# A change to a kernel

A Trainium2 kernel in raw Bass for eight cores. Each change is traced through the code before it is run; then its result is given, and at the end why.

## The inputs

From the reference program:

~~~python
D_MODEL = 1024
BATCH = 8
SEQ = 2048
DEPTH = 2
RET_HEADS = 4
RET_DK = D_MODEL // RET_HEADS
RET_DV = 2 * RET_DK
RET_CHUNK = 128
ROPE_BASE = 10000.0
HGRN_HEADS = 8
HGRN_DK = D_MODEL // HGRN_HEADS
HGRN_DV = D_MODEL // HGRN_HEADS
HGRN_CHUNK = 64
LB_FLOOR = 1e-30
FNET_GROUPS = 4
FNET_WIDTH = D_MODEL
FNET_GROUP_DIM = FNET_WIDTH // FNET_GROUPS
D_FF = 2816
CONV_W = 3
N_BRANCH = 3
EPS = 1e-6
RET_QK_W = RET_HEADS * RET_DK
RET_V_W = RET_HEADS * RET_DV
HGRN_K_W = HGRN_HEADS * HGRN_DK
HGRN_V_W = HGRN_HEADS * HGRN_DV
D_IN = 2 * RET_QK_W + 2 * RET_V_W + 3 * HGRN_K_W + 2 * HGRN_V_W + FNET_WIDTH + N_BRANCH * D_MODEL
def setup_inputs(seed: int = 0) -> dict:
    key = jax.random.key(seed)
    ks = jax.random.split(key, 14)
    f32 = jnp.float32
    def nrm(k, shape, fan_in):
        return jax.random.normal(k, shape, f32) * (fan_in ** -0.5)
    x = jax.random.normal(ks[0], (BATCH, SEQ, D_MODEL), f32)
    positions = jnp.tile(jnp.arange(SEQ, dtype=jnp.int32)[None, :], (BATCH, 1))
    norm_w = 1.0 + 0.05 * jax.random.normal(ks[1], (DEPTH, 4, D_MODEL), f32)
    w_in = nrm(ks[2], (DEPTH, D_MODEL, D_IN), D_MODEL)
    hgrn_lb_logits = jax.random.normal(ks[3], (2, DEPTH, HGRN_K_W), f32)
    hgrn_norm_w = 1.0 + 0.05 * jax.random.normal(ks[4], (DEPTH, HGRN_DV), f32)
    w_ret_o = nrm(ks[5], (DEPTH, RET_V_W, D_MODEL), RET_V_W)
    w_hgrn_o = nrm(ks[6], (DEPTH, HGRN_V_W, D_MODEL), HGRN_V_W)
    w_fnet = nrm(ks[7], (DEPTH, FNET_WIDTH, D_MODEL), FNET_WIDTH)
    w_out = nrm(ks[8], (DEPTH, D_MODEL, D_MODEL), D_MODEL)
    w_up = nrm(ks[9], (DEPTH, D_MODEL, 2 * D_FF), D_MODEL)
    conv_w = nrm(ks[10], (DEPTH, CONV_W, 2 * D_FF), CONV_W)
    conv_b = 0.01 * jax.random.normal(ks[11], (DEPTH, 2 * D_FF), f32)
    w_down = nrm(ks[12], (DEPTH, D_FF, D_MODEL), D_FF)
    return {"x": x, "positions": positions, "norm_w": norm_w, "w_in": w_in,
            "hgrn_lb_logits": hgrn_lb_logits, "hgrn_norm_w": hgrn_norm_w,
            "w_ret_o": w_ret_o, "w_hgrn_o": w_hgrn_o, "w_fnet": w_fnet, "w_out": w_out,
            "w_up": w_up, "conv_w": conv_w, "conv_b": conv_b, "w_down": w_down}
~~~

## The kernel

This version passes the check below. Parts that the changes do not touch are left out, as marked.

~~~python
import contextlib
import numpy as np
import concourse.bass as bass
import concourse.mybir as mybir
from concourse.bass_utils import run_bass_kernel_spmd
F32 = mybir.dt.float32
BF16 = mybir.dt.bfloat16
I32 = mybir.dt.int32
AF = mybir.ActivationFunctionType
ALU = mybir.AluOpType
D = 1024
S = 2048
DEPTH = 2
DFF = 2816
DIN = 15360
NT = 16
NG = 4
EPSV = 1e-6
C_RQ, C_RK, C_RV, C_RG, C_HQ, C_HZF, C_HZB, C_HI, C_HG, C_FU, C_GA = 0, 1024, 2048, 4096, 6144, 7168, 8192, 9216, 10240, 11264, 12288
# ... lines 20 to 31 left out
class Steps:
    def __init__(self, sem, known, names):
        self.sem, self.known, self.names, self.n = sem, known, names, 0
    def step(self, *name):
        self.n += 1
        self.names[name] = self.n
        return self.sem, 1
    def here(self, *name):
        self.names[name] = self.n
    def after(self, *name):
        return self.sem, (self.known[name] if self.known else 1)
    def mine(self):
        return self.sem, self.n
class Ring:
    def __init__(self, tiles, sems):
        self.tiles, self.sems, self.k = tiles, sems, 0
    def load(self):
        self.k += 1
        return self.sems[(self.k - 1) % len(self.sems)], 16
    def tile(self, k):
        return self.tiles[k % len(self.tiles)]
    def landed(self, k):
        return self.sems[k % len(self.sems)], 16 * (k // len(self.sems) + 1)
def program(nc, known, names, nlayers):
    dx = nc.dram_tensor("x", [S, D], F32, kind="ExternalInput").ap()
    dpos = nc.dram_tensor("pos", [1, S], I32, kind="ExternalInput").ap()
    dnw = nc.dram_tensor("norm_w", [DEPTH * 4, D], F32, kind="ExternalInput").ap()
    dwin = nc.dram_tensor("w_in", [DEPTH, D, DIN], F32, kind="ExternalInput").ap()
    dwro = nc.dram_tensor("w_ret_o", [DEPTH, 2048, D], F32, kind="ExternalInput").ap()
    dwho = nc.dram_tensor("w_hgrn_o", [DEPTH, D, D], F32, kind="ExternalInput").ap()
    dwfn = nc.dram_tensor("w_fnet", [DEPTH, D, D], F32, kind="ExternalInput").ap()
    dwout = nc.dram_tensor("w_out", [DEPTH, D, D], F32, kind="ExternalInput").ap()
# ... lines 64 to 72 left out
    dout = nc.dram_tensor("out", [S, D], F32, kind="ExternalOutput").ap()
    dxs = nc.dram_tensor("xs", [S, D], F32, kind="Internal").ap()
    es = contextlib.ExitStack()
    def sem(name):
        return es.enter_context(nc.semaphore(name))
    pe = Steps(sem("pe_done"), known and known["pe"], names["pe"])
    act = Steps(sem("act_done"), known and known["act"], names["act"])
    dve = Steps(sem("dve_done"), known and known["dve"], names["dve"])
    def tile(name, off, shape, dt):
        n = 1
        for d in shape:
            n *= d
        assert off % 4 == 0 and SB0 + off + n * (2 if dt == BF16 else 4) <= SB_END, (name, off, shape)
        t = nc.alloc_sbuf_tensor_at(name, [128, n], dt, offset=SB0 + off)[:]
        if len(shape) > 1:
            ax = " ".join("d%d" % i for i in range(len(shape)))
            t = t.rearrange("p (%s) -> p %s" % (ax, ax), **{"d%d" % i: shape[i] for i in range(len(shape) - 1)})
        return t
    class Map:
        def __init__(self, off):
            self.off = off
        def __call__(self, name, shape, dt):
            n = 2 if dt == BF16 else 4
            for d in shape:
                n *= d
            t = tile(name, self.off, shape, dt)
            self.off += (n + 63) // 64 * 64
            return t
    pt = es.enter_context(nc.psum_tensor("pt", [128, 4096], F32))[:]
    ps = [pt[:, b * 512:(b + 1) * 512] for b in range(8)]
# ... lines 103 to 107 left out
    def rows(d):
        return d.rearrange("(t p) d -> p t d", p=128)
# ... lines 110 to 112 left out
    ident = m("ident", [128], BF16)
# ... lines 114 to 116 left out
    epsb = m("epsb", [1], F32)
# ... lines 118 to 123 left out
    XNT_B = 6144
    MRG_B = XNT_B + 32768
    POOL_B = MRG_B + 65536
    xnT = tile("xnT", XNT_B, [8, S], BF16)
    merged = tile("merged", MRG_B, [8, S], F32)
# ... lines 129 to 171 left out
    h_Sbf = [m("h_Sbf%d" % d, [NT, 128], BF16) for d in range(2)]
    h_gate = m("h_gate", [S], BF16)
    h_St = [m("h_St%d" % d, [128], F32) for d in range(2)]
    h_Esc = [m("h_Esc%d" % d, [3, NT], F32) for d in range(2)]
# ... lines 176 to 178 left out
    htmp = m.off
# ... lines 180 to 186 left out
    hend = m.off
    m = Map(htmp)
    h_kTt = [m("h_kTt%d" % d, [NT, 128], BF16) for d in range(2)]
# ... lines 190 to 193 left out
    h_w = Ring([tile("h_w%d" % i, max(hend, m.off) + 2048 * i, [8, 128], BF16) for i in range(8)], [sem("h_w_in%d" % i) for i in range(8)])
    m = Map(POOL_B)
    f_Z = [m("f_Z%d" % q, [4, D], BF16) for q in range(4)]
    f_Zr = m("f_Zr", [D], BF16)
# ... lines 198 to 200 left out
    fa = m.off
    f_fold = [[m("f_fold%d_%d" % (i, q), [512], BF16) for q in range(4)] for i in range(4)]
    f_mid = m("f_mid", [8], BF16)
    fb = m.off
    f_ehi = [m("f_ehi%d" % i, [2052], F32) for i in range(2)]
    f_o = m("f_o", [1028], F32)
# ... lines 207 to 225 stand in the diff
    uend = m.off
    u_raw = [m("u_raw%d" % i, [S + 2], F32) for i in range(2)]
    u_hc = [m("u_hc%d" % i, [S], F32) for i in range(2)]
# ... lines 229 to 236 stand in the diff
    nx_in = Ring(n_xb, [sem("nx_in%d" % i) for i in range(4)])
    pos_in = Ring([r_pi], [sem("pos_in")])
    wqk_in, wv_in, mask_in, wg_in, qd_in = (Ring([None], [sem(n)]) for n in ("wqk_in", "wv_in", "mask_in", "wg_in", "qd_in"))
    cg_in, ftab_in, wfn_in, wout_in, wdn_in = (Ring([None], [sem(n)]) for n in ("cg_in", "ftab_in", "wfn_in", "wout_in", "wdn_in"))
    ox_in = Ring(o_xb, [sem("ox_in%d" % i) for i in range(4)])
    o_st = Ring(o_yb, [sem("o_st%d" % i) for i in range(4)])
    dx_in = Ring(d_xb, [sem("dx_in%d" % i) for i in range(3)])
    d_st = Ring(d_yb, [sem("d_st%d" % i) for i in range(3)])
    def x_of(l):
        return rows(dx) if l == 0 else rows(dxs)
# ... lines 247 to 250 left out
    def norm_sp(e, l, ni):
        w = before_norm(l, ni)
        if w[1] >= 0:
            e.wait_ge(*dve.after("end", *w))
            ring = o_st if ni else d_st
            for i in range(min(len(ring.sems), ring.k)):
                e.wait_ge(*ring.landed(ring.k - 1 - i))
        e.dma_start(out=n_nwb, in_=dnw[l * 4 + ni:l * 4 + ni + 1, :].partition_broadcast(128)).then_inc(*nwb_in.load())
        src = rows(dxs) if ni else x_of(l)
        for t in range(NT):
            if t >= 4:
                e.wait_ge(*dve.after("xn", l, ni, t - 4))
            e.dma_start(out=n_xb[t % 4], in_=src[:, t, :]).then_inc(*nx_in.load())
    def norm_act(e, l, ni):
        w = before_norm(l, ni)
        if w[1] >= 0:
            e.wait_ge(*dve.after("end", *w))
            e.wait_ge(*pe.after("end", *w))
        k0 = nk(l, ni) * NT
        def square(t):
            i = t % 4
            e.wait_ge(*act.mine())
            e.activation(out=n_junk, in_=n_xb[i], func=AF.Square, accum_out=n_sc[:, i, 0:1])._wait_ge(*nx_in.landed(k0 + t)).then_inc(*act.step("sq", l, ni, t))
            e.activation(out=n_sc[:, i, 1:2], in_=n_sc[:, i, 0:1], func=AF.Sqrt, scale=1.0 / D, bias=epsb)._wait_ge(*act.mine()).then_inc(*act.step("ms", l, ni, t))
        square(0)
        square(1)
        for t in range(NT):
            if t + 2 < NT:
                square(t + 2)
            e.activation(out=xnT[:, :, t * 128:(t + 1) * 128], in_=psb, func=AF.Copy)._wait_ge(*pe.after("tr", l, ni, t)).then_inc(*act.step("xnT", l, ni, t))
        act.here("end", "n", l, ni)
    def norm_dve(e, l, ni):
        e.wait_ge(*nwb_in.landed(4 * l + (2 if ni else 0)))
        w = before_norm(l, ni)
        if w[1] >= 0:
            e.wait_ge(*pe.after("end", *w))
            e.wait_ge(*dve.after("end", *w))
        for t in range(NT):
            i = t % 4
            if t >= 4:
                e.wait_ge(*pe.after("tr", l, ni, t - 4))
            e.reciprocal(out=n_sc[:, i, 2:3], in_=n_sc[:, i, 1:2])._wait_ge(*act.after("ms", l, ni, t)).then_inc(*dve.step("rs", l, ni, t))
            e.scalar_tensor_tensor(out=n_xnb[i].rearrange("p a b -> p (a b)"), in0=n_xb[i], scalar=n_sc[:, i, 2:3], in1=n_nwb, op0=ALU.mult, op1=ALU.mult)._wait_ge(*dve.mine()).then_inc(*dve.step("xn", l, ni, t))
        dve.here("end", "n", l, ni)
    def norm_pe(e, l, ni):
        w = before_norm(l, ni)
        if w[1] >= 0:
            e.wait_ge(*act.after("end", *w))
            e.wait_ge(*dve.after("end", *w))
        for t in range(NT):
            if t >= 1:
                e.wait_ge(*act.after("xnT", l, ni, t - 1))
            for c in range(8):
                r = e.transpose(out=psb[:, c, :], in_=n_xnb[t % 4][:, c, :], identity=ident)
                if c == 0:
                    r._wait_ge(*dve.after("xn", l, ni, t))
                if c == 7:
                    r.then_inc(*pe.step("tr", l, ni, t))
    V_PAIRS = (12, 14, 8, 10, 6, 4, 2, 0)
    def keys_of(b):
        return ps[b].bitcast(BF16).rearrange("p (j d) -> p j d", j=4)
    def two(t):
        return t.rearrange("p (a n) -> p a n", a=2)
    def kdec(h, d):
        c0 = P_RKD + h * 8 + d * 4
# ... lines 316 to 321 stand in the diff
                e.wait_ge(*dve.after("qd", l, h - 1, 3))
# ... lines 323 to 329 stand in the diff
            e.dma_start(out=r_wv, in_=wcols(dwin[l], C_RV + h * 512, 512)).then_inc(*wv_in.load())
            e.dma_start(out=r_wq, in_=wcols(dwin[l], C_RQ + h * 256, 256)).then_inc(*wqk_in.load())
            e.dma_start(out=r_wk, in_=wcols(dwin[l], C_RK + h * 256, 256)).then_inc(wqk_in.sems[0], 16)
            if h > 0:
                e.wait_ge(*pe.after("g", l, h - 1, 3, 3))
            e.dma_start(out=r_wg[0], in_=wcols(dwin[l], C_RG + h * 512, 256)).then_inc(*wg_in.load())
            e.dma_start(out=r_wg[1], in_=wcols(dwin[l], C_RG + h * 512 + 256, 256)).then_inc(wg_in.sems[0], 16)
            if h > 0:
                e.wait_ge(*dve.after("pt", l, h - 1, 3, 3))
            e.dma_start(out=r_mask, in_=dmask[h, :, :]).then_inc(*mask_in.load())
        e.wait_ge(*pe.after("v", l, 3, 7))
        for c in range(8):
            if c >= 2:
                e.wait_ge(*pe.after("y", l, c - 2, 3))
            e.dma_start(out=r_wro.tile(8 * l + c), in_=dwro[l].rearrange("(c p) n -> p c n", p=128)[:, :, c * 128:(c + 1) * 128]).then_inc(*r_wro.load())
            e.dma_start(out=r_wga.tile(8 * l + c), in_=wcols(dwin[l], C_GA + c * 128, 128)).then_inc(*r_wga.load())
    def ret_pe(e, l):
        e.wait_ge(*act.after("end", "n", l, 0))
        def values(h, p, b):
            for i in range(2):
                t = V_PAIRS[p] + i
                for k in range(8):
                    r = e.matmul(ps[b + i], lhsT=xnT[:, k, t * 128:(t + 1) * 128], rhs=r_wv[:, k, :], start=k == 0, stop=k == 7)
            r.then_inc(*pe.step("v", l, h, p))
        def project(h, w, b, g, name):
            for dc in range(2):
                for k in range(8):
                    r = e.matmul(ps[b + dc], lhsT=w[:, k, dc * 128:(dc + 1) * 128], rhs=xnT[:, k, g * 512:(g + 1) * 512], start=k == 0, stop=k == 7)
            r.then_inc(*pe.step(name, l, h, g))
        def turn_keys(h, g, b):
            for j in range(4):
                for dc in range(2):
                    t = 4 * g + j
                    r = e.transpose(out=keys_of(b)[:, j, dc * 128:(dc + 1) * 128], in_=r_kT[:, dc, t * 128:(t + 1) * 128], identity=ident)
# ... lines 364 to 376 left out
        for h in range(4):
# ... lines 378 to 408 left out
            for g in range(NG):
                gs = slice(g * 512, (g + 1) * 512)
# ... lines 411 to 450 left out
        for c in range(8):
            e.wait_ge(*r_wga.landed(8 * l + c))
            e.wait_ge(*r_wro.landed(8 * l + c))
            for g in range(NG):
                gs = slice(g * 512, (g + 1) * 512)
# ... lines 456 to 514 left out
    def ret_dve(e, l):
# ... lines 516 to 529 left out
        for h in range(4):
            if h > 0:
                scale_out(h - 1, 3)
            for g in (3, 2, 1, 0):
                gs = slice(g * 512, (g + 1) * 512)
                for i in range(2):
                    dst = (r_qT, r_kT)[i]
# ... lines 537 to 555 left out
            for g in range(NG):
                gs = slice(g * 512, (g + 1) * 512)
# ... lines 558 to 567 left out
                for j in range(4):
                    off = 384 - 128 * j
                    e.tensor_tensor(out=r_PT[j], in0=ps[4 + j], in1=r_mask[:, off:off + 512], op=ALU.mult)._wait_ge(*pe.after("sc", l, h, g, j)).then_inc(*dve.step("pt", l, h, g, j))
# ... lines 571 to 573 left out
        for c in range(8):
            for g in range(NG):
                gs = slice(g * 512, (g + 1) * 512)
# ... lines 577 to 581 left out
    def hgrn_pool(e, l):
# ... lines 583 to 595 left out
        for c in range(8):
            for i in range(2):
# ... lines 598 to 604 left out
                if i == 0:
                    src = dwho[l].rearrange("(h p) n -> p h n", p=128)[:, :, c * 128:(c + 1) * 128]
                else:
                    src = wcols(dwin[l], C_GA + 1024 + c * 128, 128)
                e.dma_start(out=h_w.tile(hk(l, n)), in_=src).then_inc(*h_w.load())
                n += 1
    def hgrn_pe(e, l):
# ... lines 612 to 688 left out
        for c in range(8):
# ... lines 690 to 692 left out
            for g in range(NG):
                gs = slice(g * 512, (g + 1) * 512)
# ... lines 695 to 703 left out
    def hgrn_act(e, l):
# ... lines 705 to 710 left out
        for h in range(8):
            for g in range(NG):
                gs = slice(g * 512, (g + 1) * 512)
# ... lines 714 to 763 left out
    def hgrn_dve(e, l):
# ... lines 765 to 782 left out
        for h in range(8):
            if h > 0:
                e.wait_ge(*pe.after("o", l, h - 1, NT - 1))
            for g in range(NG):
                gs = slice(g * 512, (g + 1) * 512)
# ... lines 788 to 810 left out
            if h > 0:
                e.wait_ge(*act.after("S", l, h - 1, NT - 1, 1))
            for d in range(2):
                e.memset(h_St[d], 0.0).then_inc(*dve.step("hS0", l, h))
            e.wait_ge(*dve.mine())
            for n in range(NT):
                for d in range(2):
                    c = n if d == 0 else NT - 1 - n
                    e.wait_ge(*dve.after("hS", l, h, n - 1, d) if n > 0 else dve.mine())
                    e.scalar_tensor_tensor(out=h_St[d], in0=h_St[d], scalar=h_Esc[d][:, 0, c:c + 1], in1=h_ut[d], op0=ALU.mult, op1=ALU.add)._wait_ge(*act.after("ut", l, h, n, d)).then_inc(*dve.step("hS", l, h, n, d))
            for c in range(NT):
# ... lines 822 to 826 left out
                if c % 4 == 3:
                    g = c // 4
                    gs = slice(g * 512, (g + 1) * 512)
                    e.wait_ge(*dve.mine())
                    e.tensor_tensor(out=h_tq, in0=ps[g % 2], in1=h_rstd, op=ALU.mult)._wait_ge(*act.after("hrstd", l, h, g)).then_inc(*dve.step("htq", l, h, g))
                    e.scalar_tensor_tensor(out=h_hoT[:, h, gs], in0=h_tq, scalar=prm[:, P_HNW + l:P_HNW + l + 1], in1=h_gate[:, gs], op0=ALU.mult, op1=ALU.mult)._wait_ge(*dve.mine()).then_inc(*dve.step("ho", l, h, g))
        for c in range(8):
            for g in range(NG):
                gs = slice(g * 512, (g + 1) * 512)
                e.wait_ge(*dve.mine())
                e.tensor_tensor(out=h_tq, in0=ps[g % 2], in1=h_sgt, op=ALU.mult)._wait_ge(*act.after("hsga", l, c, g)).then_inc(*dve.step("htq2", l, c, g))
                e.tensor_tensor(out=merged[:, c, gs], in0=merged[:, c, gs], in1=h_tq, op=ALU.add)._wait_ge(*dve.mine()).then_inc(*dve.step("hy", l, c, g))
        dve.here("end", "h", l)
    def fft_pool(e, l):
        e.wait_ge(*dve.after("end", "h", l))
        for ct in range(8):
            if ct == 1:
                e.dma_start(out=f_cg, in_=dcg.rearrange("z (c p) n -> p z c n", p=128)).then_inc(*cg_in.load())
            if ct >= 6:
                e.wait_ge(*pe.after("fu", l, ct - 6))
            e.dma_start(out=f_wfu.tile(8 * l + ct), in_=wcols(dwin[l], C_FU + ct * 128, 128)).then_inc(*f_wfu.load())
        for q in range(4):
            e.dma_start(out=f_tab[q], in_=ddft[q].rearrange("(t p) m -> p t m", p=128)).then_inc(ftab_in.sems[0], 16)
        e.dma_start(out=f_row, in_=dfrow[:, :]).then_inc(*ftab_in.load())
        e.wait_ge(*pe.after("fz", l, 3, 3))
# ... lines 852 to 858 stand in the diff
            e.wait_ge(*f_wfu.landed(8 * l + ct))
            for b in (2, 3, 0, 1):
                if ct > 0 and b == 2:
                    e.wait_ge(*act.after("fhi", l, ct - 1))
                elif ct > 0 and b == 0:
                    e.wait_ge(*dve.after("fo", l, ct - 1))
                for k in range(8):
                    r = e.matmul(ps[b], lhsT=f_wfu.tile(8 * l + ct)[:, k, :], rhs=xnT[:, k, b * 512:(b + 1) * 512], start=k == 0, stop=k == 7)
                if b == 3:
                    r.then_inc(*pe.step("fuh", l, ct))
                elif b == 1:
                    r.then_inc(*pe.step("fu", l, ct))
        def fz(G):
            if G == 0:
                e.wait_ge(cg_in.sems[0], 16 * (l + 1))
            for q in range(4):
# ... lines 875 to 877 left out
                for j in range(4):
                    ob = pt[:, (4 + 2 * (q % 2)) * 512 + j * 256:(4 + 2 * (q % 2)) * 512 + (j + 1) * 256]
# ... lines 880 to 888 left out
        for G in range(4):
            for cc in range(2):
                r = e.matmul(pt[0:1, G * 256:(G + 1) * 256], lhsT=f_mid[:, 2 * G + cc:2 * G + cc + 1], rhs=f_cg[:, 0, cc, :], start=cc == 0, stop=cc == 1)
# ... lines 892 to 895 left out
        for c in range(8):
            cs = slice(c * 128, (c + 1) * 128)
            b0 = 4 * (c % 2)
            if c >= 2:
                e.wait_ge(*dve.after("fy", l, c - 2))
# ... lines 901 to 916 left out
        for c in range(8):
            e.wait_ge(*f_wga.landed(8 * l + c))
            for g in range(NG):
                gs = slice(g * 512, (g + 1) * 512)
                b0 = 2 * (g % 4)
                n = c * NG + g
                if n >= 4:
                    e.wait_ge(*dve.after("ft", l, c - 1, g))
                for k in range(8):
                    r = e.matmul(ps[b0], lhsT=f_wga.tile(8 * l + c)[:, k, :], rhs=xnT[:, k, gs], start=k == 0, stop=k == 7)
                r.then_inc(*pe.step("fga", l, c, g))
                for k in range(8):
                    r = e.matmul(ps[b0 + 1], lhsT=f_wfn[:, k, c * 128:(c + 1) * 128], rhs=f_y[:, k, gs], start=k == 0, stop=k == 7)
                r.then_inc(*pe.step("fw", l, c, g))
        pe.here("end", "f", l)
    def fft_act(e, l):
        e.wait_ge(*pe.after("end", "h", l))
        e.wait_ge(*dve.after("fpad", l))
        def fz(G):
            for q in range(4):
                zb = (4 + 2 * (q % 2)) * 512
                e.activation(out=f_Z[q][:, :, G * 256:(G + 1) * 256], in_=pt[:, zb:zb + 1024].rearrange("p (a b) -> p a b", a=4), func=AF.Copy)._wait_ge(*pe.after("fz", l, G, q)).then_inc(*act.step("fz", l, G, q))
        for ct in range(8):
# ... lines 940 to 942 left out
            e.activation(out=f_ehi[ct % 2][:, 1024:2048], in_=pt[:, 1024:2048], func=AF.Copy)._wait_ge(*pe.after("fuh", l, ct)).then_inc(*act.step("fhi", l, ct))
            if ct in (2, 4, 6):
                fz(ct // 2 - 1)
        e.activation(out=f_Zr[0:1, :], in_=pt[0:1, 0:1024], func=AF.Copy)._wait_ge(*pe.after("fzr", l)).then_inc(*act.step("fzr", l))
        fz(3)
        for c in range(8):
# ... lines 949 to 953 left out
            else:
                e.wait_ge(*dve.after("fy", l, c - 1))
            e.activation(out=f_qt, in_=pt[:, (b0 + 2) * 512:(b0 + 4) * 512], func=AF.Copy)._wait_ge(*pe.after("fq", l, c)).then_inc(*act.step("fq", l, c))
            e.activation(out=f_y[:, c, 1024:1025], in_=ps[b0 + 2][:, 0:1], func=AF.Copy).then_inc(*act.step("fy1", l, c))
            e.activation(out=f_y[:, c, 0:1], in_=ps[b0][:, 0:1], func=AF.Copy)._wait_ge(*pe.after("fp", l, c)).then_inc(*act.step("fy0", l, c))
        for c in range(8):
# ... lines 960 to 968 stand in the diff
        e.wait_ge(*pe.after("end", "h", l))
        e.wait_ge(*act.after("end", "h", l))
        e.wait_ge(*dve.after("end", "h", l))
        for i in range(2):
            e.memset(f_ehi[i][:, 2048:2049], 0.0).then_inc(*dve.step("fpad", l))
        e.memset(f_o[:, 1024:1025], 0.0).then_inc(*dve.step("fpad", l))
        e.wait_ge(*dve.mine())
        for ct in range(8):
# ... lines 977 to 979 left out
            if ct > 0:
                e.wait_ge(*dve.mine())
            e.tensor_tensor(out=x[:, 0:1024], in0=pt[:, 0:1024], in1=x[:, 2048:1024:-1], op=ALU.add)._wait_ge(*pe.after("fu", l, ct)).then_inc(*dve.step("fe", l, ct))
            e.tensor_tensor(out=f_o[:, 0:1024], in0=pt[:, 0:1024], in1=x[:, 2048:1024:-1], op=ALU.subtract).then_inc(*dve.step("fo", l, ct))
            if ct >= 4:
                e.wait_ge(*pe.after("fz", l, ct // 2 - 2, 3))
            e.wait_ge(*dve.mine())
            e.tensor_tensor(out=fold[0], in0=x[:, 0:512], in1=x[:, 1024:512:-1], op=ALU.add).then_inc(*dve.step("fold", l, ct, 0))
            e.tensor_tensor(out=fold[1], in0=x[:, 0:512], in1=x[:, 1024:512:-1], op=ALU.subtract).then_inc(*dve.step("fold", l, ct, 1))
            e.tensor_tensor(out=fold[2], in0=f_o[:, 1:513], in1=f_o[:, 1023:511:-1], op=ALU.add).then_inc(*dve.step("fold", l, ct, 2))
            e.tensor_tensor(out=fold[3], in0=f_o[:, 0:512], in1=f_o[:, 1024:512:-1], op=ALU.subtract).then_inc(*dve.step("fold", l, ct, 3))
            e.tensor_copy(out=f_mid[:, ct:ct + 1], in_=x[:, 512:513]).then_inc(*dve.step("fmid", l, ct))
        for c in range(8):
# ... lines 993 to 995 left out
            e.tensor_tensor(out=y[:, 2:1024:2], in0=ps[b0][:, 1:512], in1=f_qt[:, 1:512], op=ALU.subtract).then_inc(*dve.step("fy_", l, c, 0))
            e.tensor_tensor(out=y[:, 2046:1024:-2], in0=ps[b0][:, 1:512], in1=f_qt[:, 1:512], op=ALU.add).then_inc(*dve.step("fy_", l, c, 1))
            e.tensor_tensor(out=y[:, 1:1024:2], in0=ps[b0 + 1], in1=f_qt[:, 512:1024], op=ALU.subtract).then_inc(*dve.step("fy_", l, c, 2))
            e.tensor_tensor(out=y[:, 2047:1024:-2], in0=ps[b0 + 1], in1=f_qt[:, 512:1024], op=ALU.add).then_inc(*dve.step("fy", l, c))
        for c in range(8):
# ... lines 1001 to 1106 stand in the diff
            for i in range(2):
                ch = i * 22 + f
                cw = prm[:, P_CW + (l * 3 + 1) * 44 + ch:P_CW + (l * 3 + 1) * 44 + ch + 1]
                cb = prm[:, P_CB + l * 44 + ch:P_CB + l * 44 + ch + 1]
                if f > 0:
                    e.wait_ge(*dve.after("fa", l, f - 1))
                for g in range(NG):
                    gs = slice(g * 512, (g + 1) * 512)
                    e.activation(out=u_raw[i][:, 1 + g * 512:1 + (g + 1) * 512], in_=ps[i * 4 + g], func=AF.Copy)._wait_ge(*pe.after("up", l, f, i, g)).then_inc(*act.step("raw", l, f, i, g))
# ... lines 1116 to 1136 stand in the diff
                for j in (0, 2):
                    cw = prm[:, P_CW + (l * 3 + j) * 44 + ch:P_CW + (l * 3 + j) * 44 + ch + 1]
                    e.wait_ge(*dve.mine())
# ... lines 1140 to 1183 stand in the diff
    @block.gpsimd
    def _(e):
        for l in range(nlayers):
# ... lines 1187 to 1216 stand in the diff
        e.wait_ge(*cst_in.landed(0))
        for i, t in enumerate((ident, onesb, maskf, maskb)):
            e.tensor_copy(out=t, in_=cst32[:, i * 128:(i + 1) * 128]).then_inc(*dve.step("const"))
# ... lines 1220 to 1231 stand in the diff
def build_program(nlayers=None):
    nlayers = DEPTH_RUN if nlayers is None else nlayers
    known = {"pe": {}, "act": {}, "dve": {}}
    program(bass.Bass("TRN2", target_bir_lowering=False), None, known, nlayers)
    nc = bass.Bass("TRN2", target_bir_lowering=False)
    program(nc, known, {"pe": {}, "act": {}, "dve": {}}, nlayers)
    return nc
def _constants():
# ... lines 1240 to 1265 left out
    dft = (dft / np.sqrt(S)).astype(np.float32)
# ... lines 1267 to 1269 left out
def kernel(x, positions, norm_w, w_in, hgrn_lb_logits, hgrn_norm_w, w_ret_o, w_hgrn_o, w_fnet, w_out,
# ... lines 1271 to 1292 left out
    res = run_bass_kernel_spmd(nc, in_maps, core_ids=list(range(8)))
    return np.stack([np.asarray(r["out"], f32) for r in res.results], axis=0)
~~~

## The check

Each version is built for the chip and then run in the instruction-level simulator with its race detector on. The run must end, and the outputs must be finite and agree with the reference within bounds. A version can fail by a data race, a semaphore race, a deadlock, NaN or inf, wrong values, a read of memory that it has not written, or a refusal by the build. The simulator fills memory that was never written with NaN and refuses most reads of bytes that still belong to an earlier tile. The race detector takes semaphore waits and drains, with what follows from them, as order. Queue order serves between TensorE's matmuls and transposes, except in the row-tile case below; on another engine it does not order a compute instruction's write after an earlier compute instruction's read, whatever the distance. It also counts as data races, when nothing orders them, two engines on one PSUM bank and 32-partition quadrant, reads included; two matmuls from different row tiles of one tiling mode into one bank and quadrant; and two Pool instructions in which different Q7 cores both read or both write the same 16 partitions, the cores being counted from each operand's start partition. A wait on an engine's compute instruction covers its earlier compute instructions. Most reads of SBUF or PSUM bytes last written under another tensor's name are refused, padding included.

## Change 1, to the kernel above

~~~diff
--- before.py
+++ after.py
@@ -207,19 +207,23 @@
     f_wfu = Ring([m("f_wfu%d" % i, [8, 128], BF16) for i in range(6)], [sem("f_wfu_in%d" % i) for i in range(6)])
     m = Map(fb)
     f_y = m("f_y", [8, S], BF16)
+    fq = m.off
     f_qt = m("f_qt", [1024], F32)
     f_wfn = tile("f_wfn", fa, [8, D], BF16)
     m = Map(POOL_B)
-    f_wga = Ring([m("f_wga%d" % i, [8, 128], BF16) for i in range(8)], [sem("f_wga_in%d" % i) for i in range(8)])
-    f_sg = [m("f_sg%d" % i, [512], F32) for i in range(2)]
-    f_tq = [m("f_tq%d" % i, [512], F32) for i in range(2)]
-    m = Map(POOL_B)
+    f_mb = m("f_mb", [8, S], BF16)
+    f_wga = Ring([m("f_wga%d" % i, [8, 128], BF16) for i in range(2)], [sem("f_wga_in%d" % i) for i in range(2)])
+    mwo = m.off
+    f_sg = [tile("f_sg%d" % i, fq + 2048 * i, [512], F32) for i in range(2)]
+    assert mwo + 16384 <= fa
+    m = Map(MRG_B)
     o_nwb = m("o_nwb", [D], F32)
+    o_nw2 = m("o_nw2", [D], F32)
     o_xb = [m("o_xb%d" % i, [D], F32) for i in range(4)]
     o_yb = [m("o_yb%d" % i, [D], F32) for i in range(4)]
+    o_xnb = [m("o_xnb%d" % i, [8, 128], BF16) for i in range(2)]
     o_sc = m("o_sc", [4, 8], F32)
-    o_mb = [m("o_mb%d" % i, [8, 128], BF16) for i in range(2)]
-    o_w = m("o_w", [8, D], BF16)
+    o_w = tile("o_w", mwo, [8, D], BF16)
     u_actT = tile("u_actT", MRG_B, [22, S], BF16)
     m = Map(MRG_B + 22 * S * 2)
     u_wdn = m("u_wdn", [22, D], BF16)
@@ -229,8 +233,10 @@
     u_w = Ring([m("u_w%d" % i, [8, 128], BF16) for i in range(2)], [sem("u_w_in%d" % i) for i in range(2)])
     m = Map(uend)
     d_nwb = m("d_nwb", [D], F32)
+    d_nw2 = m("d_nw2", [D], F32)
     d_xb = [m("d_xb%d" % i, [D], F32) for i in range(3)]
     d_yb = [m("d_yb%d" % i, [D], F32) for i in range(3)]
+    d_xnb = [m("d_xnb%d" % i, [8, 128], BF16) for i in range(2)]
     d_sc = m("d_sc", [3, 8], F32)
     cst_in, prm_in = Ring([cst32], [sem("cst_in")]), Ring([prm], [sem("prm_in")])
     nwb_in = Ring([None], [sem("nwb_in")])
@@ -316,6 +322,9 @@
         return prm[:, c0:c0 + 4].rearrange("p (j o) -> p j o", o=1).broadcast_to([128, 4, 256])
     def ret_sp(e, l):
         e.wait_ge(*dve.after("end", "n", l, 0))
+        if l > 0:
+            for i in range(3):
+                e.wait_ge(*d_st.landed(d_st.k - 1 - i))
         e.dma_start(out=r_pi, in_=dpos[0:1, :].partition_broadcast(128)).then_inc(*pos_in.load())
         for h in range(4):
             if h > 0:
@@ -323,7 +332,9 @@
             e.dma_start(out=r_qd, in_=drqd[h:h + 1, :].partition_broadcast(128)).then_inc(*qd_in.load())
     def ret_pool(e, l):
         if l > 0:
-            e.wait_ge(*dve.after("xn", l, 0, 0))
+            e.wait_ge(*pe.after("end", "u", l - 1))
+            for i in range(3):
+                e.wait_ge(*d_st.landed(NT * l - 1 - i))
         for h in range(4):
             if h > 0:
                 e.wait_ge(*pe.after("v", l, h - 1, 7))
@@ -852,7 +863,11 @@
         e.dma_start(out=f_wfn, in_=dwfn[l].rearrange("(c p) n -> p c n", p=128)).then_inc(*wfn_in.load())
         e.wait_ge(*pe.after("fp", l, 7))
         for c in range(8):
+            if c >= 2:
+                e.wait_ge(*pe.after("fga", l, c - 2, 3))
             e.dma_start(out=f_wga.tile(8 * l + c), in_=wcols(dwin[l], C_GA + 2048 + c * 128, 128)).then_inc(*f_wga.load())
+            if c == 1:
+                mix_pool(e, l)
     def fft_pe(e, l):
         e.wait_ge(*dve.after("end", "h", l))
         def fu(ct):
@@ -960,9 +975,9 @@
             for g in range(NG):
                 n = c * NG + g
                 if n >= 2:
-                    e.wait_ge(*dve.after("ft", l, (n - 2) // 4, (n - 2) % 4))
+                    e.wait_ge(*dve.after("fm", l, (n - 2) // 4, (n - 2) % 4))
                 elif n == 0:
-                    e.wait_ge(*pe.after("fp", l, 7))
+                    e.wait_ge(*dve.after("fy", l, 7))
                 e.activation(out=f_sg[n % 2], in_=ps[2 * (g % 4)], func=AF.Sigmoid)._wait_ge(*pe.after("fga", l, c, g)).then_inc(*act.step("fsg", l, c, g))
         act.here("end", "f", l)
     def fft_dve(e, l):
@@ -1001,106 +1016,154 @@
             for g in range(NG):
                 gs = slice(g * 512, (g + 1) * 512)
                 n = c * NG + g
-                if n >= 2:
-                    e.wait_ge(*dve.after("fm", l, (n - 2) // 4, (n - 2) % 4))
                 e.wait_ge(*act.after("fsg", l, c, g))
-                e.tensor_tensor(out=f_tq[n % 2], in0=ps[2 * (g % 4) + 1], in1=f_sg[n % 2], op=ALU.mult)._wait_ge(*pe.after("fw", l, c, g)).then_inc(*dve.step("ft", l, c, g))
-                e.tensor_tensor(out=merged[:, c, gs], in0=merged[:, c, gs], in1=f_tq[n % 2], op=ALU.add)._wait_ge(*dve.mine()).then_inc(*dve.step("fm", l, c, g))
+                e.tensor_tensor(out=f_sg[n % 2], in0=ps[2 * (g % 4) + 1], in1=f_sg[n % 2], op=ALU.mult)._wait_ge(*pe.after("fw", l, c, g)).then_inc(*dve.step("ft", l, c, g))
+                e.tensor_tensor(out=f_mb[:, c, gs], in0=merged[:, c, gs], in1=f_sg[n % 2], op=ALU.add)._wait_ge(*dve.mine()).then_inc(*dve.step("fm", l, c, g))
         dve.here("end", "f", l)
+    def follows(kind, l):
+        if kind == "o":
+            return (l, 2)
+        return (l + 1, 0) if l + 1 < nlayers else None
+    def resid_tiles(kind):
+        return (o_xb, o_yb, o_sc, o_nwb, o_nw2, o_xnb, ox_in, o_st) if kind == "o" else (d_xb, d_yb, d_sc, d_nwb, d_nw2, d_xnb, dx_in, d_st)
+    def resid_sp(e, kind, l):
+        xb, yb, sc, nwb, nw2, xnb, x_in, st = resid_tiles(kind)
+        nb = len(xb)
+        e.wait_ge(*(dve.after("end", "f", l) if kind == "o" else dve.after("fa", l, 21)))
+        nr = l * 4 + (1 if kind == "o" else 3)
+        e.dma_start(out=nwb, in_=dnw[nr:nr + 1, :].partition_broadcast(128)).then_inc(*nwb_in.load())
+        if follows(kind, l):
+            nr = follows(kind, l)[0] * 4 + follows(kind, l)[1]
+            e.dma_start(out=nw2, in_=dnw[nr:nr + 1, :].partition_broadcast(128)).then_inc(*nwb_in.load())
+        src = x_of(l) if kind == "o" else rows(dxs)
+        dst = rows(dout) if kind == "u" and l == nlayers - 1 else rows(dxs)
+        for t in range(NT + 2):
+            if t < NT:
+                if t >= nb:
+                    e.wait_ge(*dve.after("res", kind, l, t - nb))
+                if kind == "u":
+                    e.wait_ge(*o_st.landed(NT * l + t))
+                e.dma_start(out=xb[t % nb], in_=src[:, t, :]).then_inc(*x_in.load())
+            if t >= 2:
+                e.wait_ge(*dve.after("res", kind, l, t - 2))
+                e.dma_start(out=dst[:, t - 2, :], in_=yb[(t - 2) % nb]).then_inc(*st.load())
+    def resid_pe(e, kind, l, product):
+        nxt = follows(kind, l)
+        def turn(t):
+            tb = ps[6 + t % 2].bitcast(BF16).rearrange("p (a b) -> p a b", a=8)
+            if t >= 2:
+                e.wait_ge(*act.after("xnT", *nxt, t - 2))
+            e.wait_ge(*dve.after("xn", *nxt, t))
+            for c in range(8):
+                r = e.transpose(out=tb[:, c, :], in_=resid_tiles(kind)[5][t % 2][:, c, :], identity=ident)
+            r.then_inc(*pe.step("tr", *nxt, t))
+        for t in range(NT):
+            if t >= 3:
+                e.wait_ge(*dve.after("rn", kind, l, t - 3))
+            product(t, 2 * (t % 3)).then_inc(*pe.step("pr", kind, l, t))
+            if nxt and t >= 2:
+                turn(t - 2)
+        if nxt:
+            turn(NT - 2)
+            turn(NT - 1)
+        pe.here("end", kind, l)
+    def resid_act(e, kind, l):
+        xb, yb, sc, nwb, nw2, xnb, x_in, st = resid_tiles(kind)
+        nb = len(yb)
+        nxt = follows(kind, l)
+        for t in range(NT + 2):
+            if t < NT:
+                i = t % nb
+                if t >= nb:
+                    e.wait_ge(*st.landed(NT * l + t - nb))
+                    if nxt:
+                        e.wait_ge(*dve.after("xn", *nxt, t - nb))
+                b = 2 * (t % 3)
+                e.activation(out=yb[i], in_=pt[:, b * 512:(b + 2) * 512], func=AF.Square, accum_out=sc[:, i, 0:1])._wait_ge(*pe.after("pr", kind, l, t)).then_inc(*act.step("q", kind, l, t))
+                e.activation(out=sc[:, i, 1:2], in_=sc[:, i, 0:1], func=AF.Sqrt, scale=1.0 / D, bias=epsb)._wait_ge(*act.mine()).then_inc(*act.step("ms", kind, l, t))
+            if nxt and 1 <= t <= NT:
+                i = (t - 1) % nb
+                if t >= 3:
+                    e.wait_ge(*pe.after("tr", *nxt, t - 3))
+                e.activation(out=xnb[(t - 1) % 2].rearrange("p a b -> p (a b)"), in_=yb[i], func=AF.Square, accum_out=sc[:, i, 3:4])._wait_ge(*dve.after("res", kind, l, t - 1)).then_inc(*act.step("q2", kind, l, t - 1))
+                e.activation(out=sc[:, i, 4:5], in_=sc[:, i, 3:4], func=AF.Sqrt, scale=1.0 / D, bias=epsb)._wait_ge(*act.mine()).then_inc(*act.step("ms2", kind, l, t - 1))
+            if nxt and t >= 2:
+                tb = ps[6 + t % 2].bitcast(BF16).rearrange("p (a b) -> p a b", a=8)
+                e.activation(out=xnT[:, :, (t - 2) * 128:(t - 1) * 128], in_=tb, func=AF.Copy)._wait_ge(*pe.after("tr", *nxt, t - 2)).then_inc(*act.step("xnT", *nxt, t - 2))
+        if nxt:
+            act.here("end", "n", *nxt)
+        act.here("end", kind, l)
+    def resid_dve(e, kind, l):
+        xb, yb, sc, nwb, nw2, xnb, x_in, st = resid_tiles(kind)
+        nb = len(yb)
+        nxt = follows(kind, l)
+        e.wait_ge(*nwb_in.landed(4 * l + (2 if kind == "o" else 4 if nxt else 3)))
+        for t in range(NT + 1):
+            if t < NT:
+                i = t % nb
+                b = 2 * (t % 3)
+                e.reciprocal(out=sc[:, i, 2:3], in_=sc[:, i, 1:2])._wait_ge(*act.after("ms", kind, l, t)).then_inc(*dve.step("rs", kind, l, t))
+                e.wait_ge(*x_in.landed(NT * l + t))
+                e.scalar_tensor_tensor(out=yb[i], in0=pt[:, b * 512:(b + 2) * 512], scalar=sc[:, i, 2:3], in1=nwb, op0=ALU.mult, op1=ALU.mult)._wait_ge(*dve.mine()).then_inc(*dve.step("rn", kind, l, t))
+                e.tensor_tensor(out=yb[i], in0=yb[i], in1=xb[i], op=ALU.add)._wait_ge(*dve.mine()).then_inc(*dve.step("res", kind, l, t))
+            if nxt and t >= 1:
+                i = (t - 1) % nb
+                e.reciprocal(out=sc[:, i, 5:6], in_=sc[:, i, 4:5])._wait_ge(*act.after("ms2", kind, l, t - 1)).then_inc(*dve.step("rs2", kind, l, t - 1))
+                e.scalar_tensor_tensor(out=xnb[(t - 1) % 2].rearrange("p a b -> p (a b)"), in0=yb[i], scalar=sc[:, i, 5:6], in1=nw2, op0=ALU.mult, op1=ALU.mult)._wait_ge(*dve.mine()).then_inc(*dve.step("xn", *nxt, t - 1))
+        if nxt:
+            dve.here("end", "n", *nxt)
+        dve.here("end", kind, l)
+    def mix_pool(e, l):
+        e.wait_ge(*pe.after("fp", l, 7))
+        e.dma_start(out=o_w, in_=dwout[l].rearrange("(c p) n -> p c n", p=128)).then_inc(*wout_in.load())
     def mix_sp(e, l):
-        e.wait_ge(*dve.after("end", "f", l))
-        e.dma_start(out=o_nwb, in_=dnw[l * 4 + 1:l * 4 + 2, :].partition_broadcast(128)).then_inc(*nwb_in.load())
-        for t in range(NT):
-            i = t % 4
-            if t >= 4:
-                e.wait_ge(*dve.after("o_res", l, t - 4))
-            e.dma_start(out=o_xb[i], in_=x_of(l)[:, t, :]).then_inc(*ox_in.load())
-            if t >= 2:
-                e.wait_ge(*dve.after("o_res", l, t - 2))
-                e.dma_start(out=rows(dxs)[:, t - 2, :], in_=o_yb[(t - 2) % 4]).then_inc(*o_st.load())
-        for t in (NT - 2, NT - 1):
-            e.wait_ge(*dve.after("o_res", l, t))
-            e.dma_start(out=rows(dxs)[:, t, :], in_=o_yb[t % 4]).then_inc(*o_st.load())
-    def mix_pool(e, l):
-        e.wait_ge(*dve.after("end", "f", l))
-        e.dma_start(out=o_w, in_=dwout[l].rearrange("(c p) n -> p c n", p=128)).then_inc(*wout_in.load())
+        resid_sp(e, "o", l)
     def mix_pe(e, l):
         e.wait_ge(*dve.after("end", "f", l))
         e.wait_ge(*wout_in.landed(l))
-        for t in range(NT):
-            e.wait_ge(*act.after("mb", l, t))
-            if t >= 2:
-                e.wait_ge(*dve.after("o_n1", l, t - 2))
+        def product(t, b):
             for hh in range(2):
                 for c in range(8):
-                    r = e.matmul(ps[(t % 2) * 2 + hh], lhsT=o_mb[t % 2][:, c, :], rhs=o_w[:, c, hh * 512:(hh + 1) * 512], start=c == 0, stop=c == 7)
-            r.then_inc(*pe.step("wo", l, t))
-        pe.here("end", "o", l)
+                    r = e.matmul(ps[b + hh], lhsT=f_mb[:, c, t * 128:(t + 1) * 128], rhs=o_w[:, c, hh * 512:(hh + 1) * 512], start=c == 0, stop=c == 7)
+            return r
+        resid_pe(e, "o", l, product)
     def mix_act(e, l):
         e.wait_ge(*dve.after("end", "f", l))
-        def narrow(t):
-            if t >= 2:
-                e.wait_ge(*pe.after("wo", l, t - 2))
-            e.activation(out=o_mb[t % 2], in_=merged[:, :, t * 128:(t + 1) * 128], func=AF.Copy).then_inc(*act.step("mb", l, t))
-        narrow(0)
-        for t in range(NT):
-            if t + 1 < NT:
-                narrow(t + 1)
-            i = t % 4
-            if t >= 4:
-                e.wait_ge(*o_st.landed(NT * l + t - 4))
-            e.wait_ge(*act.mine())
-            e.activation(out=o_yb[i][:, 0:512], in_=ps[(t % 2) * 2], func=AF.Square, accum_out=o_sc[:, i, 0:1])._wait_ge(*pe.after("wo", l, t)).then_inc(*act.step("o_q0", l, t))
-            e.activation(out=o_yb[i][:, 512:1024], in_=ps[(t % 2) * 2 + 1], func=AF.Square, accum_out=o_sc[:, i, 1:2]).then_inc(*act.step("o_q1", l, t))
-            e.activation(out=o_sc[:, i, 3:4], in_=o_sc[:, i, 2:3], func=AF.Sqrt, scale=1.0 / D, bias=epsb)._wait_ge(*dve.after("o_ss", l, t)).then_inc(*act.step("o_ms", l, t))
-        act.here("end", "o", l)
+        e.wait_ge(*pe.after("end", "f", l))
+        resid_act(e, "o", l)
     def mix_dve(e, l):
-        e.wait_ge(*nwb_in.landed(4 * l + 1))
-        for t in range(NT):
-            i = t % 4
-            if t >= 4:
-                e.wait_ge(*dve.after("o_res", l, t - 4))
-            e.tensor_tensor(out=o_sc[:, i, 2:3], in0=o_sc[:, i, 0:1], in1=o_sc[:, i, 1:2], op=ALU.add)._wait_ge(*act.after("o_q1", l, t)).then_inc(*dve.step("o_ss", l, t))
-            e.reciprocal(out=o_sc[:, i, 4:5], in_=o_sc[:, i, 3:4])._wait_ge(*act.after("o_ms", l, t)).then_inc(*dve.step("o_rs", l, t))
-            e.wait_ge(*dve.mine())
-            for hh in range(2):
-                hs = slice(hh * 512, (hh + 1) * 512)
-                e.scalar_tensor_tensor(out=o_yb[i][:, hs], in0=ps[(t % 2) * 2 + hh], scalar=o_sc[:, i, 4:5], in1=o_nwb[:, hs], op0=ALU.mult, op1=ALU.mult).then_inc(*dve.step("o_n%d" % hh, l, t))
-            e.wait_ge(*dve.mine())
-            e.tensor_tensor(out=o_yb[i], in0=o_yb[i], in1=o_xb[i], op=ALU.add)._wait_ge(*ox_in.landed(NT * l + t)).then_inc(*dve.step("o_res", l, t))
-        dve.here("end", "o", l)
+        resid_dve(e, "o", l)
     def ffn_pool(e, l):
-        e.wait_ge(*act.after("end", "n", l, 2))
-        e.wait_ge(*dve.after("end", "n", l, 2))
+        e.wait_ge(*dve.after("end", "f", l))
         for f in range(22):
             for i in range(2):
                 if f >= 1:
                     e.wait_ge(*pe.after("up", l, f - 1, i, 3))
                 e.dma_start(out=u_w.tile(i), in_=wcols(dwup[l], i * DFF + f * 128, 128)).then_inc(*u_w.load())
-            if f == 0:
+            if f == 1:
+                e.wait_ge(*pe.after("end", "o", l))
                 e.dma_start(out=u_wdn, in_=dwdn[l].rearrange("(f p) n -> p f n", p=128)).then_inc(*wdn_in.load())
     def ffn_pe(e, l):
-        e.wait_ge(*act.after("end", "n", l, 2))
         for f in range(22):
             for i in range(2):
                 e.wait_ge(*u_w.landed(44 * l + 2 * f + i))
                 for g in range(NG):
                     if f >= 1:
                         e.wait_ge(*act.after("hc", l, f - 1, i, g))
+                    elif i == 0:
+                        e.wait_ge(*act.after("xnT", l, 2, 4 * g + 3))
                     for k in range(8):
                         r = e.matmul(ps[i * 4 + g], lhsT=u_w.tile(i)[:, k, :], rhs=xnT[:, k, g * 512:(g + 1) * 512], start=k == 0, stop=k == 7)
                     r.then_inc(*pe.step("up", l, f, i, g))
         e.wait_ge(*act.after("hc", l, 21, 1, 3))
         e.wait_ge(*dve.after("fa", l, 21))
         e.wait_ge(*wdn_in.landed(l))
-        for t in range(NT):
-            if t >= 2:
-                e.wait_ge(*dve.after("d_n1", l, t - 2))
+        def product(t, b):
             for hh in range(2):
                 for f in range(22):
-                    r = e.matmul(ps[(t % 2) * 2 + hh], lhsT=u_actT[:, f, t * 128:(t + 1) * 128], rhs=u_wdn[:, f, hh * 512:(hh + 1) * 512], start=f == 0, stop=f == 21)
-            r.then_inc(*pe.step("dn", l, t))
-        pe.here("end", "u", l)
+                    r = e.matmul(ps[b + hh], lhsT=u_actT[:, f, t * 128:(t + 1) * 128], rhs=u_wdn[:, f, hh * 512:(hh + 1) * 512], start=f == 0, stop=f == 21)
+            return r
+        resid_pe(e, "u", l, product)
     def ffn_act(e, l):
         e.wait_ge(*dve.after("pad", l))
         for f in range(22):
@@ -1116,21 +1179,16 @@
                     e.activation(out=u_hc[i][:, gs], in_=ps[i * 4 + g], func=AF.Identity, scale=cw, bias=cb).then_inc(*act.step("hc", l, f, i, g))
             e.activation(out=u_hc[0], in_=u_hc[0], func=AF.Gelu_apprx_tanh)._wait_ge(*dve.after("conv", l, f, 0, 1)).then_inc(*act.step("gelu", l, f))
         e.wait_ge(*dve.after("fa", l, 21))
-        for t in range(NT):
-            i = t % 3
-            if t >= 3:
-                e.wait_ge(*d_st.landed(NT * l + t - 3))
-            e.wait_ge(*act.mine())
-            e.activation(out=d_yb[i][:, 0:512], in_=ps[(t % 2) * 2], func=AF.Square, accum_out=d_sc[:, i, 0:1])._wait_ge(*pe.after("dn", l, t)).then_inc(*act.step("d_q0", l, t))
-            e.activation(out=d_yb[i][:, 512:1024], in_=ps[(t % 2) * 2 + 1], func=AF.Square, accum_out=d_sc[:, i, 1:2]).then_inc(*act.step("d_q1", l, t))
-            e.activation(out=d_sc[:, i, 3:4], in_=d_sc[:, i, 2:3], func=AF.Sqrt, scale=1.0 / D, bias=epsb)._wait_ge(*dve.after("d_ss", l, t)).then_inc(*act.step("d_ms", l, t))
-        act.here("end", "u", l)
+        resid_act(e, "u", l)
     def ffn_dve(e, l):
-        e.wait_ge(*pe.after("tr", l, 2, 15))
+        e.wait_ge(*pe.after("end", "o", l))
+        e.wait_ge(*pe.after("end", "f", l))
         for i in range(2):
             e.memset(u_raw[i][:, 0:1], 0.0).then_inc(*dve.step("pad", l))
             e.memset(u_raw[i][:, S + 1:S + 2], 0.0).then_inc(*dve.step("pad", l))
         e.wait_ge(*dve.mine())
+        for j in range(4):
+            e.wait_ge(*o_st.landed(NT * l + 12 + j))
         for f in range(22):
             for i in range(2):
                 ch = i * 22 + f
@@ -1140,44 +1198,19 @@
                     e.scalar_tensor_tensor(out=u_hc[i], in0=u_raw[i][:, j:j + S], scalar=cw, in1=u_hc[i], op0=ALU.mult, op1=ALU.add)._wait_ge(*act.after("hc", l, f, i, 3)).then_inc(*dve.step("conv", l, f, i, j // 2))
             e.wait_ge(*dve.mine())
             e.tensor_tensor(out=u_actT[:, f, :], in0=u_hc[0], in1=u_hc[1], op=ALU.mult)._wait_ge(*act.after("gelu", l, f)).then_inc(*dve.step("fa", l, f))
-        e.wait_ge(*nwb_in.landed(4 * l + 3))
-        for t in range(NT):
-            i = t % 3
-            if t >= 3:
-                e.wait_ge(*dve.after("d_res", l, t - 3))
-            e.tensor_tensor(out=d_sc[:, i, 2:3], in0=d_sc[:, i, 0:1], in1=d_sc[:, i, 1:2], op=ALU.add)._wait_ge(*act.after("d_q1", l, t)).then_inc(*dve.step("d_ss", l, t))
-            e.reciprocal(out=d_sc[:, i, 4:5], in_=d_sc[:, i, 3:4])._wait_ge(*act.after("d_ms", l, t)).then_inc(*dve.step("d_rs", l, t))
-            e.wait_ge(*dve.mine())
-            for hh in range(2):
-                hs = slice(hh * 512, (hh + 1) * 512)
-                e.scalar_tensor_tensor(out=d_yb[i][:, hs], in0=ps[(t % 2) * 2 + hh], scalar=d_sc[:, i, 4:5], in1=d_nwb[:, hs], op0=ALU.mult, op1=ALU.mult).then_inc(*dve.step("d_n%d" % hh, l, t))
-            e.wait_ge(*dve.mine())
-            e.tensor_tensor(out=d_yb[i], in0=d_yb[i], in1=d_xb[i], op=ALU.add)._wait_ge(*dx_in.landed(NT * l + t)).then_inc(*dve.step("d_res", l, t))
-        dve.here("end", "u", l)
+        resid_dve(e, "u", l)
     def ffn_sp(e, l):
-        dst = rows(dout if l == nlayers - 1 else dxs)
-        e.wait_ge(*dve.after("fa", l, 21))
-        e.dma_start(out=d_nwb, in_=dnw[l * 4 + 3:l * 4 + 4, :].partition_broadcast(128)).then_inc(*nwb_in.load())
-        for t in range(NT):
-            if t >= 3:
-                e.wait_ge(*dve.after("d_res", l, t - 3))
-            e.dma_start(out=d_xb[t % 3], in_=rows(dxs)[:, t, :]).then_inc(*dx_in.load())
-            if t >= 2:
-                e.wait_ge(*dve.after("d_res", l, t - 2))
-                e.dma_start(out=dst[:, t - 2, :], in_=d_yb[(t - 2) % 3]).then_inc(*d_st.load())
-        for t in (NT - 2, NT - 1):
-            e.wait_ge(*dve.after("d_res", l, t))
-            e.dma_start(out=dst[:, t, :], in_=d_yb[t % 3]).then_inc(*d_st.load())
+        resid_sp(e, "u", l)
     block = es.enter_context(nc.Block())
     @block.sync
     def _(e):
         e.dma_start(out=cst32, in_=dcst[:, :]).then_inc(*cst_in.load())
         e.dma_start(out=prm, in_=dprm[:, :]).then_inc(*prm_in.load())
         for l in range(nlayers):
-            norm_sp(e, l, 0)
+            if l == 0:
+                norm_sp(e, l, 0)
             ret_sp(e, l)
             mix_sp(e, l)
-            norm_sp(e, l, 2)
             ffn_sp(e, l)
         for i in range(3):
             e.wait_ge(*d_st.landed(d_st.k - 1 - i))
@@ -1187,30 +1220,29 @@
             ret_pool(e, l)
             hgrn_pool(e, l)
             fft_pool(e, l)
-            mix_pool(e, l)
             ffn_pool(e, l)
     @block.tensor
     def _(e):
         e.wait_ge(*dve.after("consts"))
         for l in range(nlayers):
-            norm_pe(e, l, 0)
+            if l == 0:
+                norm_pe(e, l, 0)
             ret_pe(e, l)
             hgrn_pe(e, l)
             fft_pe(e, l)
             mix_pe(e, l)
-            norm_pe(e, l, 2)
             ffn_pe(e, l)
     @block.scalar
     def _(e):
         e.wait_ge(*dve.after("consts"))
         e.wait_ge(*prm_in.landed(0))
         for l in range(nlayers):
-            norm_act(e, l, 0)
+            if l == 0:
+                norm_act(e, l, 0)
             ret_act(e, l)
             hgrn_act(e, l)
             fft_act(e, l)
             mix_act(e, l)
-            norm_act(e, l, 2)
             ffn_act(e, l)
     @block.vector
     def _(e):
@@ -1220,12 +1252,12 @@
         e.memset(epsb, EPSV).then_inc(*dve.step("consts"))
         e.wait_ge(*prm_in.landed(0))
         for l in range(nlayers):
-            norm_dve(e, l, 0)
+            if l == 0:
+                norm_dve(e, l, 0)
             ret_dve(e, l)
             hgrn_dve(e, l)
             fft_dve(e, l)
             mix_dve(e, l)
-            norm_dve(e, l, 2)
             ffn_dve(e, l)
     es.close()
 DEPTH_RUN = DEPTH
~~~

### Trace

1. Hunks in order.
 - Layout: `f_mb` at POOL_B, `f_wga` cut to 2 slots, `o_w` moved to `mwo`, `f_sg` aliased on `f_qt`, o tiles moved to MRG_B, new `nw2`/`xnb` for o and d.
 - `ret_sp`/`ret_pool`: waits for layer l > 0.
 - `fft_pool`: `f_wga` throttle, `mix_pool` at c == 1.
 - `fft_act`/`fft_dve`: gate in place, bf16 merge into `f_mb`.
 - New `resid_*`: projection, residual and next norm, banks 0-5 and 6-7.
 - `ffn_*`: gates altered. The blocks run the separate norm only at l == 0.

2. Space. `f_mb` is 32768 B and `f_wga` 4096, so `mwo` = POOL_B+36864 and `o_w` ends at +53248. Is that at most `fa`? `f_Z` is 32768 and `f_Zr` 2048. Four 512x512 bf16 tables are likely 16384 and `f_cg` 2048, already 53248 before `f_row`. The sizes of lines 198-200 are left out, so this sum is an inference; on it the assert holds. For the d tiles from `uend`: 8192 + 12288 + 12288 + 4096 + 128 = 36992. `u_raw` + `u_hc` + `u_w` is 16512 + 16384 + 4096 = 36992. The end does not move.

3. `nwb_in` counts, one semaphore. Loads: norm0 0, o 1, o_nw2 2, d 3, d_nw2 4, then layer 1: 5, 6, 7. Waits: o uses 4l+2 (2, 6); u uses 4l+4 = 4, then 4l+3 = 7 with no follower. Can a later load fill a wait early? Load 3 is gated on `dve.after("fa", l, 21)`, which DVE reaches after its own wait on 2, and load 5 on a later "end f". Each wait needs every issued load in full.

4. FFT tail. `f_wga` slot c%2 is reloaded after `fga` c-2, g=3, and PE waited `landed(8*l + c-2)` before that; 8l is even, so slot and semaphore agree. `f_sg` overlays `f_qt`: n=0 waits `dve.after("fy", l, 7)`, the last reader. n>=2 waits `fm` n-2, the last reader of the slot, since `ft` works in place and `fm` waits `dve.mine()`. `f_mb` covers `f_Z`: `fm` follows `fsg`, which follows `fy` 7, then `fy0`, then `fp` 7. `o_w` over the tables waits `pe.after("fp", l, 7)`. Whether Q matmuls precede `fp` is in left-out lines, though ACT takes "fq" before "fp". Nothing printed contradicts it.

5. mix entry. o tiles take 8192+32768+4096+128 = 45184 B over `merged`. SP, ACT and PE wait `dve end f`, whose count covers the last `fm`. `xnT` is rewritten by ACT; its last readers are `fga`, and ACT waits `pe end f`. Banks 0-7 were last read by `fsg`/`ft`, both behind `end f`.

6. Loop by hand, kind o, nb=4.
 - t=0: PE writes banks 0,1; ACT squares into `yb[0]`; DVE waits `ms`, then `rn`, `res`.
 - t=1: ACT `q2` 0 waits `res` 0; DVE `xn` 0 waits `ms2` 0.
 - t=2: PE runs `turn(0)` into bank 6.
 - t=3: product reuses banks 0,1 after `rn` 0, itself behind ACT's `q` 0.
 - t=8: ACT waits `o_st` 4 and `xn` 4; `q2` 7 waits `tr` 5, same parity of `xnb`.
 - t=16: ACT does `q2` 15 and `xnT` 14; t=17 does `xnT` 15, bank 7.
 PSUM: a 2 KiB bank holds 1024 bf16, so [8,128] fits; pairs 0-5 are disjoint from 6-7. Two-bank reads cover 1024 fp32.

7. Is there a cycle? PE at t needs `rn` t-3, then `xn` t-2. `xn` t-2 comes in DVE iteration t-1 and needs ACT's `q2` t-2 in iteration t-1, which needs `pr` t-1 and `tr` t-4. Every index is already issued. SP iteration t stores t-2 after `res` t-2, and load t needs only `res` t-nb. ACT's wait on store t-3 (d) is met by SP iteration t-1. No cycle.

8. Same-engine hazards. ACT rewriting `sc[:, i, 0:1]` after its earlier `ms` read is ordered by `xn` t-nb, or by `d_st` t-3 in the last layer, since that store follows `res`, `rn`, `rs` and `ms`. DVE rewriting `sc` columns 2 and 5 follows ACT steps that already waited for the earlier `xn`. `yb` rewriting waits both the store and `xn`. `xnb` is filled first as junk by ACT, then by DVE after `ms2`, under the same name.

9. FFN entry. `up` f=0 writes ps[0] after only `xnT` 3: is `rn` 15 (bank 0) still reading? `turn(15)` earlier on PE waited `xn` 15, behind `rn` 15. Banks 6-7 under i=1 come after i=0, g=3 waited `xnT` 15. `u_w` loads early after `dve end f`; it lies where `f_sg`/`f_y` end, both dead then because `ft` waited `fw`. `u_wdn` waits `pe end o`, covering `f_mb` and `o_w`. `u_raw` pads wait `pe end o`. `u_actT` over the o tiles waits `o_st` 12-15; stores 0-11 were awaited by ACT before `q` 4-15.

10. u tail. `d_xnb` at +32768 covers `u_w`'s bytes; its first write follows `pr` 0, after all `up`. xs row t is read after `o_st.landed(NT*l + t)`, and stored after `res` t. Semaphore index (16l+t)%3 and tile t%3 differ in layer 1, but ring load and `landed` use the same counter.

11. Layer boundary. `ret_pool` waits `pe end u` and stores 13-15. `ret_sp` waits `dve end n` and the stores, which also orders layer 1's xs reads. Is anything still reading? `xn` 15 implies `tr` 13, so PE `tr` 14 and 15 may still be reading `d_xnb` when `r_pi` is loaded. `d_xnb` is at POOL_B+102400..106496. The places of `r_pi`, `r_qd` and the first DVE rope writes are left out, so this remains open. ACT itself is safe, having waited `tr` 15, and `ret_pe` waits `act end n`, freeing banks 6-7.

12. New operands. VectorE takes one PSUM input in `rn` and `ft`; all tiles start at partition 0; GpSimd only issues DMAs. The Trainium skill's PSUM page allows VectorE at most one PSUM tensor input, which is kept. Zero regions cause no trouble: each product bank runs one group at a time.

13. Forecast. No printed line shows a fault. The riskiest access that closes is `up` f=0 on bank 0, closed by `turn(15)`'s wait on `xn` 15. The remaining doubt is a data race at the layer boundary on `d_xnb`, which depends on unseen offsets. A pass is the likelier result.

Verdict before the run: it passes the check (chance of passing: 69 in 100).

### Result

The version passed the check. It also gave the right result on a Trainium2 chip.

## Why change 1 passed

A near version failed with a data race:

~~~text
RaceCondition: Single-core race (core 0)
WRITE(u_w0_215) without proper synchronization with prior op READ(f_sg0_193) which is DVE instruction #1777, but this WRITE is only synchronized with DVE instructions through #1770. The current op is SDMA packets on SWDGE queue 0 (qPoolDynamic) engines 0,1,2,3,4,5,6,7,8,9,10,11,12,13,14,15 (#120 on engine 0).
Prior Instruction I-34620 : DVE TensorTensor wait:S[dve_done]>=1776 out=[dt.bfloat16@f_mb_190_set+15360:[[16384, 128], [1, 512]]] in=[dt.float32@merged_53_set+15360:[[16384, 128], [1, 512]], dt.float32@f_sg0_193_set:[[512, 128], [1, 512]]] op=AluOpType.add  update:S[dve_done]++1
[cut]
~~~

From that version to this one:

~~~diff
--- before.py
+++ after.py
@@ -1135,5 +1135,5 @@
         resid_dve(e, "o", l)
     def ffn_pool(e, l):
-        e.wait_ge(*pe.after("end", "f", l))
+        e.wait_ge(*dve.after("end", "f", l))
         for f in range(22):
             for i in range(2):
~~~

The place that broke in the near version is the first `u_w` load. In the near version's run, `u_w0` lands on bytes of `f_sg0`. The change brought this about: it moved `f_sg` to `fq + 2048 * i` and let the FFN weights load before the mix ends.

In the near version `ffn_pool` waited `e.wait_ge(*pe.after("end", "f", l))`. The last PE wait on DVE in `fft_pe` is `dve.after("ft", l, c - 1, g)` at n = 31, which is `ft` of n = 27. With two DVE steps per n, if `ft` 27 is 1770 then `ft` 30 is 1776 and `fm` 30 is 1777. The message agrees. Its reader, #1777, waits for 1776 and writes `f_mb` at +15360 = 7·2048 + 2·512, so c = 7, g = 2, n = 30, slot 0 of `f_sg`. The load was ordered only after DVE #1770.

This version waits `e.wait_ge(*dve.after("end", "f", l))`. That count is recorded after `fm` 31, so every `f_sg` read is covered. `ft` also waits `fw`, so the PE reads of `f_y` are behind it too.

The rule comes from the message and the Trainium skill's architecture page: engines run in parallel and only semaphores order them, so matmul completion says nothing of later DVE reads.

The trace in hindsight. Step 9 decided it, though the last step ranked bank 0 as the riskiest access instead.

Step 9, "both dead then because `ft` waited `fw`": true for `f_y`; the last reader of `f_sg` is `fm`, which, of the three engines' `end f` counts, only `dve end f` covers.

Step 8, "ACT steps that already waited for the earlier `xn`": in the last layer's u tail no `xn` exists; column 2 is ordered by `st.landed`, and rewriting `yb` there waits the store alone, not "both the store and `xn`".

Step 7, "load t needs only `res` t-nb": in the u tail the load also waits `o_st.landed(NT * l + t)`, as step 10 says; those stores were issued earlier, so no cycle follows.

Step 10, "covers `u_w`'s bytes": `d_xnb` spans 32768 to 36864 and `u_w` 32896 to 36992, so 3968 of 4096 bytes; `d_sc` starts on the rest.

Steps 2, 4 and 11 rested on left-out lines. The result settles the assert and, in the simulator, the `d_xnb` doubt at the layer boundary.

To carry over. When scratch is moved and a weight load into its bytes is started earlier, find the last engine that reads the scratch and check that the load waits on that engine's own last step, or on a step that itself came after a wait for it, not just on the matmul that feeds it.
